# A change to a kernel

A Trainium2 kernel in Tile for eight cores. Each change is traced through the code before it is run; then its result is given, and at the end why.

## The reference

~~~python
import jax, jax.numpy as jnp
from jax import lax
import numpy as np
D_MODEL = 1024
BATCH = 1
SEQ = 2048
DEPTH = 1
CHUNK = 64
N_META = 16
META_PAD = CHUNK - N_META
MIX_WIDTH = D_MODEL
SWA_WIDTH = MIX_WIDTH // 2
GLA_WIDTH = MIX_WIDTH - SWA_WIDTH
SWA_HEAD_DIM = 64
SWA_Q_HEADS = SWA_WIDTH // SWA_HEAD_DIM
SWA_KV_HEADS = 2
SWA_GROUP = SWA_Q_HEADS // SWA_KV_HEADS
WINDOW = 128
WINDOW_CHUNKS = WINDOW // CHUNK
GLA_HEADS = 4
GLA_V_DIM = GLA_WIDTH // GLA_HEADS
GLA_K_DIM = GLA_V_DIM // 2
GLA_GATE_RANK = 16
GLA_GATE_NORMALIZER = 16.0
D_FF = -(-8 * D_MODEL // (3 * 256)) * 256
RMS_EPS = 1e-6
NEG_INF = -1e30
IN_SPLITS = (
    SWA_Q_HEADS * SWA_HEAD_DIM,
    SWA_KV_HEADS * SWA_HEAD_DIM,
    SWA_KV_HEADS * SWA_HEAD_DIM,
    GLA_HEADS * GLA_K_DIM,
    GLA_HEADS * GLA_K_DIM,
    GLA_HEADS * GLA_V_DIM,
    GLA_WIDTH,
    GLA_GATE_RANK,
)
IN_WIDTH = sum(IN_SPLITS)
kernel_name = "hymba_gla_swa_sink_hybrid"
def rms_norm(x, w):
    xf = x.astype(jnp.float32)
    y = xf * lax.rsqrt(jnp.mean(xf * xf, axis=-1, keepdims=True) + RMS_EPS)
    return (y * w.astype(jnp.float32)).astype(x.dtype)
def swa_sink_attention(q, k, v, sinks, valid):
    B, L = q.shape[0], q.shape[1]
    nc = L // CHUNK
    qb = q.reshape(B, nc, CHUNK, SWA_KV_HEADS, SWA_GROUP, SWA_HEAD_DIM)
    kb = k.reshape(B, nc, CHUNK, SWA_KV_HEADS, SWA_HEAD_DIM)
    vb = v.reshape(B, nc, CHUNK, SWA_KV_HEADS, SWA_HEAD_DIM)
    vmask = valid.reshape(nc, CHUNK)
    cidx = jnp.arange(nc)
    keys = [jnp.broadcast_to(kb[:, :1], kb.shape)]
    vals = [jnp.broadcast_to(vb[:, :1], vb.shape)]
    masks = [(cidx >= WINDOW_CHUNKS)[:, None] & vmask[0][None, :]]
    for off in range(WINDOW_CHUNKS - 1, -1, -1):
        pad = ((0, 0), (off, 0), (0, 0), (0, 0), (0, 0))
        keys.append(jnp.pad(kb, pad)[:, :nc])
        vals.append(jnp.pad(vb, pad)[:, :nc])
        masks.append(jnp.pad(vmask, ((off, 0), (0, 0)))[:nc] & (cidx >= off)[:, None])
    keys = jnp.concatenate(keys, axis=2)
    vals = jnp.concatenate(vals, axis=2)
    mask = jnp.concatenate(masks, axis=1)
    scale = SWA_HEAD_DIM ** -0.5
    s = jnp.einsum('bnqhgd,bnkhd->bnhgqk', qb, keys).astype(jnp.float32) * scale
    s = jnp.where(mask[None, :, None, None, None, :], s, NEG_INF)
    sink = sinks.astype(jnp.float32).reshape(SWA_KV_HEADS, SWA_GROUP)[None, None, :, :, None]
    m = jnp.maximum(jnp.max(s, axis=-1), sink)
    p = jnp.exp(s - m[..., None])
    denom = jnp.sum(p, axis=-1) + jnp.exp(sink - m)
    p = p / denom[..., None]
    o = jnp.einsum('bnhgqk,bnkhd->bnqhgd', p.astype(vals.dtype), vals)
    return o.reshape(B, L, SWA_Q_HEADS * SWA_HEAD_DIM)
def chunk_causal_gla(q, k, v, log_a, valid):
    B, L = q.shape[0], q.shape[1]
    nc = L // CHUNK
    vm = valid[None, :, None, None]
    k = jnp.where(vm, k.astype(jnp.float32), 0.0)
    log_a = jnp.where(vm, log_a, 0.0)
    qc = q.astype(jnp.float32).reshape(B, nc, CHUNK, GLA_HEADS, GLA_K_DIM) * (GLA_K_DIM ** -0.5)
    kc = k.reshape(B, nc, CHUNK, GLA_HEADS, GLA_K_DIM)
    vc = v.astype(jnp.float32).reshape(B, nc, CHUNK, GLA_HEADS, GLA_V_DIM)
    la = log_a.reshape(B, nc, CHUNK, GLA_HEADS, GLA_K_DIM)
    cum = jnp.cumsum(la, axis=2)
    total = cum[:, :, -1]
    kdec = kc * jnp.exp(total[:, :, None] - cum)
    U = jnp.einsum('bncht,bnchv->bnhtv', kdec, vc)
    G = jnp.exp(total)
    def step(S, inp):
        g, u = inp
        S = g[..., None] * S + u
        return S, S
    S0 = jnp.zeros((B, GLA_HEADS, GLA_K_DIM, GLA_V_DIM), jnp.float32)
    _, S_all = lax.scan(step, S0, (jnp.moveaxis(G, 1, 0), jnp.moveaxis(U, 1, 0)))
    S_all = jnp.moveaxis(S_all, 0, 1)
    o = jnp.einsum('bncht,bnhtv->bnchv', qc, S_all)
    return o.reshape(B, L, GLA_HEADS, GLA_V_DIM)
def setup_float32(seed: int = 0) -> dict:
    key = jax.random.key(0)
    ks = jax.random.split(key, 16)
    f32 = jnp.float32
    nrm = lambda k, shape, s: jax.random.normal(k, shape, f32) * s
    return {
        "x": nrm(ks[0], (BATCH, SEQ, D_MODEL), 1.0),
        "meta_tokens": nrm(ks[1], (N_META, D_MODEL), 1.0),
        "norm1_w": 1.0 + nrm(ks[2], (DEPTH, D_MODEL), 0.01),
        "w_in": nrm(ks[3], (DEPTH, D_MODEL, IN_WIDTH), D_MODEL ** -0.5),
        "gla_gate_w2": nrm(ks[4], (DEPTH, GLA_GATE_RANK, GLA_HEADS * GLA_K_DIM), GLA_GATE_RANK ** -0.5),
        "gla_gate_b": nrm(ks[5], (DEPTH, GLA_HEADS * GLA_K_DIM), 0.1),
        "gla_norm_w": 1.0 + nrm(ks[6], (DEPTH, GLA_V_DIM), 0.01),
        "swa_sinks": nrm(ks[7], (DEPTH, SWA_Q_HEADS), 0.5),
        "w_out": nrm(ks[8], (DEPTH, MIX_WIDTH, D_MODEL), MIX_WIDTH ** -0.5),
        "norm2_w": 1.0 + nrm(ks[9], (DEPTH, D_MODEL), 0.01),
        "w_gate": nrm(ks[10], (DEPTH, D_MODEL, D_FF), D_MODEL ** -0.5),
        "w_up": nrm(ks[11], (DEPTH, D_MODEL, D_FF), D_MODEL ** -0.5),
        "w_down": nrm(ks[12], (DEPTH, D_FF, D_MODEL), D_FF ** -0.5),
        "final_norm_w": 1.0 + nrm(ks[13], (D_MODEL,), 0.01),
    }
def reference_float32(x, meta_tokens, norm1_w, w_in, gla_gate_w2, gla_gate_b, gla_norm_w,
              swa_sinks, w_out, norm2_w, w_gate, w_up, w_down, final_norm_w):
    B = x.shape[0]
    meta = jnp.broadcast_to(meta_tokens[None].astype(x.dtype), (B, N_META, D_MODEL))
    h = jnp.concatenate([jnp.zeros((B, META_PAD, D_MODEL), x.dtype), meta, x], axis=1)
    L = h.shape[1]
    valid = jnp.arange(L) >= META_PAD
    bounds = np.cumsum(IN_SPLITS)[:-1].tolist()
    for l in range(DEPTH):
        hn = rms_norm(h, norm1_w[l])
        proj = hn @ w_in[l]
        sq, sk, sv, gq, gk, gv, gg, glr = jnp.split(proj, bounds, axis=-1)
        swa_out = swa_sink_attention(
            sq.reshape(B, L, SWA_Q_HEADS, SWA_HEAD_DIM),
            sk.reshape(B, L, SWA_KV_HEADS, SWA_HEAD_DIM),
            sv.reshape(B, L, SWA_KV_HEADS, SWA_HEAD_DIM),
            swa_sinks[l], valid)
        gate_logit = (glr @ gla_gate_w2[l] + gla_gate_b[l]).astype(jnp.float32)
        log_a = (jax.nn.log_sigmoid(gate_logit) / GLA_GATE_NORMALIZER).reshape(B, L, GLA_HEADS, GLA_K_DIM)
        gla_o = chunk_causal_gla(
            gq.reshape(B, L, GLA_HEADS, GLA_K_DIM),
            gk.reshape(B, L, GLA_HEADS, GLA_K_DIM),
            gv.reshape(B, L, GLA_HEADS, GLA_V_DIM),
            log_a, valid)
        gla_o = rms_norm(gla_o, gla_norm_w[l]).reshape(B, L, GLA_WIDTH).astype(hn.dtype)
        gla_out = gla_o * jax.nn.silu(gg)
        mix = jnp.concatenate([swa_out.astype(hn.dtype), gla_out], axis=-1) @ w_out[l]
        h = h + mix
        hn2 = rms_norm(h, norm2_w[l])
        h = h + (jax.nn.silu(hn2 @ w_gate[l]) * (hn2 @ w_up[l])) @ w_down[l]
    return rms_norm(h[:, META_PAD + N_META:], final_norm_w)
_drawn_inputs = setup_float32
def setup_float32(seed=0):
    import zlib
    import numpy as np
    out = dict(_drawn_inputs(seed))
    spreads = {}
    factors = {'norm1_w': 6.058,
     'gla_gate_b': 2.77,
     'gla_norm_w': 8.0,
     'swa_sinks': 8.0,
     'norm2_w': 8.0,
     'final_norm_w': 5.49}
    for name, (base, spread) in spreads.items():
        noise = np.random.default_rng([zlib.crc32(name.encode()), seed]).standard_normal(out[name].shape)
        drawn = base * np.exp(spread * noise) if base else spread * noise
        out[name] = __import__('jax').numpy.asarray(drawn.astype(out[name].dtype))
    for name, factor in factors.items():
        out[name] = (out[name] * factor).astype(out[name].dtype)
    return out
def setup_inputs():
    return {k: jnp.asarray(v).astype(jnp.bfloat16) for k, v in setup_float32(0).items()}
def reference(**inputs):
    out = reference_float32(**{k: v.astype(jnp.float32) for k, v in inputs.items()})
    return jax.tree.map(lambda v: v.astype(jnp.bfloat16), out)
~~~

## The kernel

This version passes the check below.

~~~python
import numpy as np
import ml_dtypes
import concourse.bass as bass
import concourse.tile as tile
from concourse import mybir
from concourse.libnrt import (
    PhysicalAddress,
    get_dma_mask_from_physical,
    logical_to_physical_core_id,
)
BF = mybir.dt.bfloat16
F32 = mybir.dt.float32
ACT = mybir.ActivationFunctionType
ALU = mybir.AluOpType
AX = mybir.AxisListType
ENG = mybir.EngineType
GROUPS = [list(range(8))]
EPS = 1e-6
NEG = -1e30
DFF = 2816
NFF = DFF // 128
NKV = 336
def input_shard_spec():
    return {}
def _tables():
    core = np.zeros((8, 88), np.float32)
    for r in range(8):
        core[r, 0] = NEG if r == 0 else 0.0
        for j in range(9):
            src = -1 if j == 8 else j
            core[r, 1 + j] = 1.0 if src < r else 0.0
            for i in range(8):
                core[r, 16 + 8 * j + i] = 1.0 if src < i < r else 0.0
    c = np.zeros((128, 400), np.float32)
    c[:, 0:128] = np.eye(128)
    a = np.arange(128)
    c[:, 128:256] = ((a[:, None] > a[None, :]) & (a[:, None] // 64 == a[None, :] // 64)) / 16.0
    c[:, 256:384] = 1.0
    for tt in range(2):
        for n in range(4):
            ch = 2 * tt + a // 64
            c[:, 384 + 8 * tt + n] = (ch == n) / 16.0
            c[:, 384 + 8 * tt + 4 + n] = (ch <= n) / 16.0
    return core, c.astype(ml_dtypes.bfloat16)
def kernel(tc, ins, outs):
    nc = tc.nc
    out = outs[0]
    x = ins["x"]
    w_in = ins["w_in"]
    core_np, const_np = _tables()
    core_d = nc.inline_tensor(core_np, name="core_tab")
    const_d = nc.inline_tensor(const_np, name="const_tab")
    from contextlib import ExitStack
    es = ExitStack()
    with es:
        cp = es.enter_context(tc.tile_pool(name="cp", bufs=1))
        wp = es.enter_context(tc.tile_pool(name="wp", bufs=1))
        wr = es.enter_context(tc.tile_pool(name="wr", bufs=6))
        sp = es.enter_context(tc.tile_pool(name="sp", bufs=2))
        pm = es.enter_context(tc.tile_pool(name="pm", bufs=4, space=bass.MemoryType.PSUM))
        pa = es.enter_context(tc.tile_pool(name="pa", bufs=2, space=bass.MemoryType.PSUM))
        pt = es.enter_context(tc.tile_pool(name="pt", bufs=2, space=bass.MemoryType.PSUM))
        p1 = tc.tile_pool(name="p1", bufs=1)
        ph1 = p1.__enter__()
        def mm_bank(shape, dt=F32):
            return pm.tile(shape, dt, name="mmb", tag="mmb")
        pid = nc.sync.partition_id()
        x0 = cp.tile([128, 2, 1024], BF, name="x0")
        x2 = ph1.tile([80, 1024], BF, name="x2")
        const = cp.tile([128, 400], BF, name="const")
        core = cp.tile([128, 88], F32, name="core")
        wrow = ph1.tile([1, 128], BF, name="wrow")
        n1 = ph1.tile([128, 1024], BF, name="n1")
        n2 = cp.tile([128, 1024], BF, name="n2")
        nf = cp.tile([128, 1024], BF, name="nf")
        for tt in range(2):
            nc.sync.dma_start(out=x0[:, tt, :], in_=x[0, bass.ds(pid * 256 + tt * 128, 128), :])
        nc.sync.dma_start(out=x2[16:80, :], in_=x[0, bass.ds((pid * 256 + 1984) % 2048, 64), :])
        nc.scalar.dma_start(out=n1[:], in_=ins["norm1_w"][0, :].partition_broadcast(128))
        nc.scalar.dma_start(out=const[:], in_=const_d[:, :])
        nc.scalar.dma_start(out=wrow[:], in_=ins["gla_norm_w"][:, :])
        nc.scalar.dma_start(out=x2[0:16, :], in_=ins["meta_tokens"][:, :])
        wi = w_in[0].rearrange("(k p) c -> p k c", p=128)
        wC = wp.tile([128, 8, 768], BF, name="wC", offset=0)
        wR = wp.tile([128, 8, 16], BF, name="wR", offset=12288)
        wA = wp.tile([128, 8, 768], BF, name="wA", offset=12544)
        wG = wp.tile([128, 8, 512], BF, name="wG", offset=24832)
        wQ = wp.tile([128, 8, 256], BF, name="wQ", offset=33024)
        for k0 in range(0, 8, 4):
            nc.sync.dma_start(out=wC[:, k0 : k0 + 4, :], in_=wi[:, k0 : k0 + 4, 0:768])
        nc.sync.dma_start(out=wR[:], in_=wi[:, :, 2304:2320])
        sk_bf = ph1.tile([128, 4], BF, name="sk_bf")
        sview = ins["swa_sinks"].rearrange("o (g r h) -> r o g h", g=2, r=2)
        for r_ in range(2):
            nc.gpsimd.dma_start(
                out=sk_bf[64 * r_ : 64 * r_ + 64, :].rearrange("p (g h) -> p g h", g=2),
                in_=sview[r_].to_broadcast([64, 2, 2]),
            )
        w2a = ph1.tile([17, 256], BF, name="w2a")
        nc.gpsimd.dma_start(out=w2a[0:16, :], in_=ins["gla_gate_w2"][0])
        nc.gpsimd.dma_start(out=w2a[16:17, :], in_=ins["gla_gate_b"][:, :])
        for k0 in range(0, 8, 4):
            nc.sync.dma_start(out=wA[:, k0 : k0 + 4, :], in_=wi[:, k0 : k0 + 4, 1024:1792])
        nc.sync.dma_start(out=core[:], in_=core_d[bass.ds(pid, 1), :].to_broadcast([128, 88]))
        wM = ph1.tile([128, 8, 192], BF, name="wM")
        w2m = ph1.tile([17, 128], BF, name="w2m")
        mp = pid // 4
        nc.sync.dma_start(out=wM[:, :, 0:128], in_=wi[:, :, bass.ds(mp * 128 + 1024, 128)])
        for h in range(2):
            nc.sync.dma_start(
                out=wM[:, :, 128 + 32 * h : 160 + 32 * h],
                in_=wi[:, :, bass.ds(mp * 256 + (pid % 4) * 32 + (1280 + 128 * h), 32)],
            )
        nc.sync.dma_start(out=w2m[0:16, :], in_=ins["gla_gate_w2"][0][:, bass.ds(mp * 128, 128)])
        nc.sync.dma_start(out=w2m[16:17, :], in_=ins["gla_gate_b"][:, bass.ds(mp * 128, 128)])
        nc.sync.dma_start(out=wG[:], in_=wi[:, :, 1792:2304])
        nc.sync.dma_start(out=wQ[:], in_=wi[:, :, 768:1024])
        nc.sync.dma_start(out=n2[:], in_=ins["norm2_w"][0, :].partition_broadcast(128))
        nc.sync.dma_start(out=nf[:], in_=ins["final_norm_w"][:].partition_broadcast(128))
        ident = const[:, 0:128]
        mstr = const[:, 128:256]
        ones = const[:, 256:384]
        epst = cp.tile([128, 1], F32, name="epst")
        nc.vector.memset(epst[:], EPS)
        nc.scalar.preload_act_table_set("natural_log_exp_and_others")
        wz = ph1.tile([128, 512], BF, name="wz")
        nc.vector.memset(wz[:], 0.0)
        wps0 = mm_bank([128, 512])
        def keep_warm(n):
            for _ in range(n):
                nc.tensor.matmul(wps0[:], wz[:, 0:128], wz[:], start=True, stop=True)
        warmup = tc.manual_schedule(engines={ENG.PE})
        warmup.__enter__()
        keep_warm(22)
        mhalf = cp.tile([128, 1], F32, name="mhalf")
        nc.vector.memset(mhalf[:], -0.5)
        hnT = ph1.tile([128, 8, NKV], BF, name="hnT")
        def rstd_of(cols, np_):
            v = sp.tile([128, 1], F32, name="fv", tag="fv", bufs=4)
            if len(cols) == 1:
                nc.vector.tensor_scalar(v[:np_], cols[0], EPS, None, ALU.add)
            else:
                nc.vector.scalar_tensor_tensor(v[:np_], cols[0], EPS, cols[1], ALU.add, ALU.add)
                for c in cols[2:]:
                    nc.vector.tensor_tensor(v[:np_], v[:np_], c, ALU.add)
            r = sp.tile([128, 1], F32, name="rstd", tag="rstd", bufs=4)
            nc.gpsimd.tensor_tensor(r[:np_], v[:np_], mhalf[:np_], ALU.pow)
            return r
        def meansq(src, np_, eng):
            ss = sp.tile([128, 1], F32, name="ss", tag="ss", bufs=4)
            junk = sp.tile([128, 1024], BF, name="junk", tag="junk")
            if eng == "act":
                nc.scalar.activation(junk[:np_], src, ACT.Square, scale=1.0 / 32, accum_out=ss[:np_])
            else:
                nc.vector.scalar_tensor_tensor(
                    junk[:np_], src, 1.0 / 1024, src, ALU.mult, ALU.mult, accum_out=ss[:np_]
                )
            return ss
        def norm_transpose(dst, src, r, w, np_, both, fill=0):
            xn = sp.tile([128, 1024], BF, name="xn", tag="xn")
            for h in range(2):
                cs = slice(512 * h, 512 * h + 512)
                nc.vector.scalar_tensor_tensor(xn[:np_, cs], src[:, cs], r[:np_], w[:np_, cs], ALU.mult, ALU.mult)
                ps = pt.tile([128, 8, 128], BF, name="trp", tag="trp")
                for k in range(4):
                    nc.tensor.transpose(
                        ps[:, k, :np_], xn[:np_, 512 * h + 128 * k : 512 * h + 128 * k + 128], ident[:np_, :np_]
                    )
                keep_warm(fill)
                if h and both:
                    nc.vector.tensor_copy(dst[:, 4:8, :], ps[:, 0:4, :np_])
                else:
                    nc.scalar.copy(dst[:, 4 * h : 4 * h + 4, :], ps[:, 0:4, :np_])
        for t in range(3):
            src, np_, c0 = (x0[:, t, :], 128, 80 + 128 * t) if t < 2 else (x2[:], 80, 0)
            ss = meansq(src, np_, "act")
            r = rstd_of([ss[:np_]], np_)
            norm_transpose(hnT[:, :, c0 : c0 + np_], src, r, n1, np_, t == 2, 1)
        warmup.__exit__(None, None, None)
        glrT = ph1.tile([17, NKV], BF, name="glrT")
        tc.keep_in_program_order(nc.gpsimd.memset(glrT[:], 1.0))
        kz = []
        for tt in range(2):
            t = ph1.tile([128, 2, 2, 2, 128], BF, name=f"kz{tt}")
            nc.vector.memset(t[:], 0.0)
            kz.append(t)
        kzm = ph1.tile([16, 2, 128], BF, name="kzm")
        nc.vector.memset(kzm[:], 0.0)
        kT = ph1.tile([128, 2, 2, NKV], BF, name="kT")
        nc.vector.memset(kT[:], 0.0)
        vwin = ph1.tile([128, 4, 2, 2, 128], BF, name="vwin")
        tc.keep_in_program_order(nc.gpsimd.memset(vwin[:], 0.0))
        vmeta = ph1.tile([128, 2, 128], BF, name="vmeta")
        tc.keep_in_program_order(nc.gpsimd.memset(vmeta[:], 0.0))
        gqz = ph1.tile([128, 2, 2, 256], BF, name="gqz")
        tc.keep_in_program_order(nc.gpsimd.memset(gqz[:], 0.0))
        gqd = ph1.tile([128, 2, 2, 256], BF, name="gqd")
        tc.keep_in_program_order(nc.gpsimd.memset(gqd[:], 0.0))
        pbuf = []
        for i in range(4):
            t = ph1.tile([128, 320], BF, name=f"pbuf{i}")
            tc.keep_in_program_order(nc.gpsimd.memset(t[:, 145:160], 0.0))
            pbuf.append(t)
        wcol = cp.tile([128, 1], F32, name="wcol")
        wps = pt.tile([128, 8, 128], BF, name="trp", tag="trp")
        nc.tensor.transpose(wps[:, 0, 0:1], wrow[:], ident[0:1, 0:1])
        nc.vector.tensor_copy(wcol[:], wps[:, 0, 0:1])
        gnf = wcol[:, 0:1]
        qT = ph1.tile([128, 4, 4, 64], BF, name="qT")
        la = ph1.tile([128, 3, 256], BF, name="la")
        esx = ph1.tile([128, 3, 256], F32, name="esx")
        lg = ph1.tile([128, 2, 8], F32, name="lg")
        dec = ph1.tile([128, 2, 8], F32, name="dec")
        snl = ph1.tile([128, 4], BF, name="snl")
        rcl = ph1.tile([128, 8, 4], BF, name="rcl")
        gv = ph1.tile([128, 2, 512], BF, name="gv")
        gvm = ph1.tile([16, 64], BF, name="gvm")
        snd = ph1.tile([128, 288], BF, name="snd")
        rcv = ph1.tile([128, 8, 288], BF, name="rcv")
        sloc = ph1.tile([128, 3, 2, 128], F32, name="sloc")
        slb = ph1.tile([128, 3, 2, 128], BF, name="slb")
        sg = ph1.tile([128, 4, 256], F32, name="sg")
        mixS = cp.tile([128, 4, 256], BF, name="mixS")
        mixG = cp.tile([128, 4, 256], BF, name="mixG")
        sinb = ph1.tile([128, 2, 128], BF, name="sinb")
        dg = ph1.tile([128, 2, 8, 128], BF, name="dg")
        STATES = (0, 1, 2, 3, 4, 5, 6, 8)
        U = [(n, g) for n in range(4) for g in range(2)]
        wo = wp.tile([128, 8, 1024], BF, name="wo", offset=45056)
        GB = 2
        NB = NFF // GB
        wg_t, wu_t, wd_t = [], [], []
        def load_wo():
            nc.vector.tensor_copy(wo[0:1, 0, 0:1], snl[0:1, 0:1])
            wov = ins["w_out"][0]
            for i in range(2):
                nc.sync.dma_start(
                    out=wo[:, 4 * i : 4 * i + 4, :], in_=wov[512 * i : 512 * i + 512, :].rearrange("(i p) c -> p i c", p=128)
                )
        def load_ffn():
            gv_ = ins["w_gate"][0].rearrange("(k p) c -> p k c", p=128)
            uv_ = ins["w_up"][0].rearrange("(k p) c -> p k c", p=128)
            for b in range(NB):
                for nm, lst, src in (("wg", wg_t, gv_), ("wu", wu_t, uv_)):
                    t = wr.tile([128, 8, GB * 128], BF, name=f"{nm}{b}", tag=nm)
                    if b == 0:
                        nc.vector.tensor_copy(t[0:1, 0, 0:1], snd[0:1, 0:1])
                    nc.sync.dma_start(out=t[:], in_=src[:, :, b * GB * 128 : (b + 1) * GB * 128])
                    lst.append(t)
            dv_ = ins["w_down"][0].rearrange("(k p) c -> p k c", p=128)
            for b in range(NB):
                t = wp.tile([128, GB, 1024], BF, name=f"wd{b}", offset=4096 * b)
                nc.sync.dma_start(out=t[:], in_=dv_[:, b * GB : (b + 1) * GB, :])
                wd_t.append(t)
        def proj_q(i):
            b = mm_bank([128, 512])
            for k in range(8):
                nc.tensor.matmul(b[:, 0:256], wC[:, k, 128 * i : 128 * i + 128], hnT[:, k, 80:336], start=k == 0, stop=k == 7)
            nc.scalar.mul(qT[:, :, i, :], b[:, 0:256].rearrange("p (n q) -> p n q", n=4), 0.125)
        def proj_k():
            b = mm_bank([128, 512])
            for k in range(8):
                nc.tensor.matmul(b[:, 0:NKV], wC[:, k, 512:640], hnT[:, k, :], start=k == 0, stop=k == 7)
            for g in range(2):
                o = 1 - g
                nc.vector.tensor_copy(kT[64 * g : 64 * g + 64, g, g, :], b[64 * g : 64 * g + 64, 0:NKV])
                nc.scalar.copy(kT[64 * o : 64 * o + 64, g, o, :], b[64 * g : 64 * g + 64, 0:NKV])
        st = {}
        def proj_glr():
            gp = pt.tile([128, 512], F32, name="trp", tag="trp")
            st["gp"] = gp
            for k in range(8):
                nc.tensor.matmul(gp[0:16, 0:NKV], wR[:, k, :], hnT[:, k, :], start=k == 0, stop=k == 7)
            nc.vector.tensor_copy(glrT[0:16, :], gp[0:16, 0:NKV])
        def scores(u):
            n, g = u
            s = pa.tile([128, 512], F32, name="scb", tag="scb")
            sv_ = s[:, 0:320].rearrange("p (h c) -> p h c", h=2)
            nc.vector.tensor_copy(sv_[:, :, 144], sk_bf[:, 2 * g : 2 * g + 2])
            lq = qT[:, n, 2 * g : 2 * g + 2, :].rearrange("p i q -> p (i q)")
            win = slice(16 + 64 * n, 144 + 64 * n)
            nc.tensor.matmul(s[:, 0:128], lq, kT[:, g, 0, win], start=True, stop=True)
            nc.tensor.matmul(s[:, 128:144], lq, kT[:, g, 0, 0:16], start=True, stop=True)
            nc.tensor.matmul(s[:, 160:176], lq, kT[:, g, 1, 0:16], start=True, stop=True)
            nc.tensor.matmul(s[:, 176:304], lq, kT[:, g, 1, win], start=True, stop=True)
            st[u] = s
        def row_max(u):
            n, g = u
            s = st[u]
            if n == 0:
                hal = s[:, 0:352].rearrange("p (h c) -> p h c", h=2)[:, :, 0:64]
                nc.vector.tensor_scalar(hal, hal, core[:, 0:1], None, ALU.add)
            nm = sp.tile([128, 2], F32, name="nm", tag="nm", bufs=3)
            sv_ = s[:, 0:320].rearrange("p (h c) -> p h c", h=2)
            nc.vector.tensor_reduce(nm[:], sv_[:, :, 0:145], AX.X, ALU.max, negate=True)
            st[u] = (s, nm)
        def exps(u):
            n, g = u
            s, nm = st[u]
            p = pbuf[(2 * n + g) % 4]
            den = sp.tile([128, 2], F32, name="den", tag="den", bufs=3)
            for hf in range(2):
                cs = slice(160 * hf, 160 * hf + 145)
                nc.scalar.activation(p[:, cs], s[:, cs], ACT.Exp, bias=nm[:, hf : hf + 1], accum_out=den[:, hf : hf + 1])
            st[u] = (p, den)
        def normalise(u):
            p, den = st[u]
            rd = sp.tile([128, 2], F32, name="rd", tag="rd", bufs=3)
            nc.vector.reciprocal(rd[:], den[:])
            for hf in range(2):
                cs = slice(160 * hf, 160 * hf + 145)
                nc.vector.tensor_scalar(p[:, cs], p[:, cs], rd[:, hf : hf + 1], None, ALU.mult)
        def transp(u):
            p, _ = st[u]
            pp = pt.tile([128, 8, 128], BF, name="trp", tag="trp")
            for m, c0 in enumerate((0, 176, 128)):
                nc.tensor.transpose(pp[:, m, :], p[:, c0 : c0 + 128], ident)
            pT = ph1.tile([128, 3, 128], BF, name="pT", tag="pT", bufs=8)
            if u[1] == 0:
                nc.vector.tensor_copy(pT[:], pp[:, 0:3, :])
            else:
                nc.scalar.copy(pT[:], pp[:, 0:3, :])
            st[u] = pT
        kvp = {}
        def kv_mm(t, k0):
            c0 = 80 + 128 * t
            if k0 == 0:
                kvp[t] = (mm_bank([128, 512]), mm_bank([128, 512]))
            kp, vp = kvp[t]
            for k in range(k0, k0 + 4):
                nc.tensor.matmul(kp[:, 0:256], hnT[:, k, c0 : c0 + 128], wA[:, k, 0:256], start=k == 0, stop=k == 7)
                nc.tensor.matmul(vp[:], hnT[:, k, c0 : c0 + 128], wA[:, k, 256:768], start=k == 0, stop=k == 7)
        def kv_out_v(t):
            nc.scalar.copy(gv[:, t, :], kvp[t][1][:])
        def kv_out_k(t):
            kv = kvp[t][0][:, 0:256].rearrange("p (r h d) -> p r h d", r=2, h=2)
            ev = esx[:, t, :].rearrange("p (r h d) -> p r h d", r=2, h=2)
            for par in range(2):
                for h in range(2):
                    hs = slice(64 * par, 64 * par + 64)
                    nc.vector.tensor_tensor(
                        kz[t][hs, par, h, :, 64 * h : 64 * h + 64], kv[hs, :, h, :], ev[hs, :, h, :], ALU.mult
                    )
        def state(n, meta=False):
            tt, par = n // 2, n % 2
            u = mm_bank([128, 2, 256])
            if meta:
                for h in range(2):
                    nc.tensor.matmul(u[:, 0, 128:160], kzm[:, h, :], gvm[:, 32 * h : 32 * h + 32], start=h == 0, stop=h == 1)
                nc.scalar.copy(snd[:, 256:288], u[:, 0, 128:160])
            for pr in range(2):
                for h in range(2):
                    nc.tensor.matmul(
                        u[:, pr, 0:128], kz[tt][:, par, h, pr, :], gv[:, tt, 256 * pr + 128 * h : 256 * pr + 128 * h + 128],
                        start=h == 0, stop=h == 1,
                    )
            if n == 0:
                nc.vector.tensor_copy(sloc[:, 0], u[:, :, 0:128])
                return
            for pr in range(2):
                dst = sloc[:, n, pr, :] if n < 3 else snd[:, 128 * pr : 128 * pr + 128]
                nc.vector.scalar_tensor_tensor(
                    dst, sloc[:, n - 1, pr, :], dec[:, pr, n : n + 1], u[:, pr, 0:128], ALU.mult, ALU.add
                )
        def proj_gq(pr):
            b = mm_bank([128, 512])
            for k in range(8):
                nc.tensor.matmul(
                    b[:, 0:256], wQ[:, k, 128 * pr : 128 * pr + 128], hnT[:, k, 80:336], start=k == 0, stop=k == 7
                )
            for h in range(2):
                hs = slice(64 * h, 64 * h + 64)
                nc.scalar.mul(gqz[hs, pr, h, :], b[hs, 0:256], 0.125)
        def gq_decay():
            for pr in range(2):
                for h in range(2):
                    hs = slice(64 * h, 64 * h + 64)
                    nc.gpsimd.tensor_tensor(
                        gqd[hs, pr, h, :].rearrange("p (n q) -> p n q", n=4),
                        gqz[hs, pr, h, :].rearrange("p (n q) -> p n q", n=4),
                        dec[hs, pr, 4:8].unsqueeze(2).to_broadcast([64, 4, 64]), ALU.mult,
                    )
        ggb = {}
        def proj_gg(hh):
            b = mm_bank([128, 2, 256])
            ggb[hh] = b
            for j in range(2):
                h = 2 * hh + j
                for k in range(8):
                    nc.tensor.matmul(
                        b[:, j, :], wG[:, k, 128 * h : 128 * h + 128], hnT[:, k, 80:336], start=k == 0, stop=k == 7
                    )
            e = sg[:, 2 * hh : 2 * hh + 2, :]
            nc.vector.tensor_scalar(e, b[:], -40.0, None, ALU.max)
            nc.scalar.activation(e, e, ACT.Exp, scale=-1.0)
            nc.scalar.activation(e, e, ACT.Ln, bias=1.0)
            nc.scalar.activation(e, e, ACT.Exp, scale=-1.0)
        def silu_out(hh):
            e = sg[:, 2 * hh : 2 * hh + 2, :]
            nc.vector.scalar_tensor_tensor(e, e, gnf, ggb[hh][:], ALU.mult, ALU.mult)
        def proj_v(n):
            c0, np_ = (16 + 64 * n, 128) if n < 4 else (0, 16)
            b = mm_bank([128, 512])
            for k in range(8):
                nc.tensor.matmul(b[:np_, 0:128], hnT[:, k, c0 : c0 + np_], wC[:, k, 640:768], start=k == 0, stop=k == 7)
            for h in range(2):
                src = b[:np_, 0:128].rearrange("p (g d) -> p g d", g=2)
                dst = vwin[:, n, :, h, 64 * h : 64 * h + 64] if n < 4 else vmeta[32 * h : 32 * h + 16, :, 64 * h : 64 * h + 64]
                if h == 0:
                    nc.scalar.copy(dst, src)
                else:
                    nc.vector.tensor_copy(dst, src)
        def values(n):
            ov = mm_bank([128, 512])
            for g in range(2):
                pT = st[n, g]
                og = ov[:, 128 * g : 128 * g + 128]
                nc.tensor.matmul(og, vwin[:, n, g, 0, :], pT[:, 0, :], start=True, stop=False)
                nc.tensor.matmul(og, vwin[:, n, g, 1, :], pT[:, 1, :], start=False, stop=False)
                nc.tensor.matmul(og, vmeta[:, g, :], pT[:, 2, :], start=False, stop=True)
            nc.scalar.copy(mixS[:, :, 64 * n : 64 * n + 64], ov[:, 0:256].rearrange("p (i q) -> p i q", i=4))
        gla = {}
        def gla_out(pr):
            ob = pa.tile([128, 2, 256], F32, name="scb", tag="scb")
            for n in range(4):
                qs = slice(64 * n, 64 * n + 64)
                own = slb[:, n, pr, :] if n < 3 else snd[:, 128 * pr : 128 * pr + 128]
                nc.tensor.matmul(ob[:, :, qs], own, gqz[:, pr, :, qs], start=True, stop=False)
                nc.tensor.matmul(ob[:, :, qs], sinb[:, pr, :], gqd[:, pr, :, qs], start=False, stop=True)
            osq = ph1.tile([128, 2, 256], BF, name="osq", tag="osq", bufs=2)
            nc.scalar.activation(osq[:], ob[:], ACT.Square)
            gla[pr] = (ob, osq)
        def gla_norm(pr):
            ob, osq = gla[pr]
            sb = pt.tile([128, 2, 256], F32, name="trp", tag="trp")
            nc.tensor.matmul(sb[:], ones, osq[:], start=True, stop=True)
            rr = ph1.tile([128, 2, 256], F32, name="rr", tag="rr", bufs=2)
            nc.scalar.activation(rr[:], sb[:], ACT.Ln, bias=epst[:], scale=1.0 / 128)
            nc.scalar.activation(rr[:], rr[:], ACT.Exp, scale=-0.5)
            nc.vector.tensor_tensor(rr[:], rr[:], sg[:, 2 * pr : 2 * pr + 2, :], ALU.mult)
            nc.vector.tensor_tensor(mixG[:, 2 * pr : 2 * pr + 2, :], rr[:], ob[:], ALU.mult)
        def collect(dst, src, name):
            with tc.collective(replica_groups=GROUPS, shared_outs=[dst[:]], sems=1, stream=name) as cc:
                (rs,) = cc.sems
                inc = cc.remote_dma_broadcast_einops(dst[:], src[:], remote_sem=rs, repeat="R p f -> S p R f")
                cc.wait_inc(rs, inc, acquire=[dst[:]])
        def soft_scores(n):
            scores((n, 0))
            scores((n, 1))
        def soft_max(n):
            for g in range(2):
                row_max((n, g))
                exps((n, g))
        region = tc.manual_schedule(engines={ENG.PE, ENG.Activation, ENG.DVE})
        region.__enter__()
        for i in range(4):
            proj_q(i)
        proj_k()
        proj_glr()
        kv_mm(0, 0)
        gp, kp0 = st["gp"], kvp[0][0]
        zb = pt.tile([128, 2, 256], F32, name="trp", tag="trp")
        for tt in range(2):
            nc.tensor.matmul(zb[:, tt, :], glrT[:, 80 + 128 * tt : 208 + 128 * tt], w2a[:], start=True, stop=True)
        nc.tensor.matmul(gp[0:16, 336:464], glrT[:, 0:16], w2m[:], start=True, stop=True)
        zv, zm = zb[:].rearrange("p a b -> p (a b)"), gp[0:16, 336:464]
        lsa = ph1.tile([128, 512], F32, name="lsa")
        lsm = ph1.tile([16, 128], F32, name="lsm")
        def log_parts(a, z):
            nc.scalar.activation(a[:], z, ACT.Abs)
            nc.scalar.activation(a[:], a[:], ACT.Exp, scale=-1.0)
            nc.scalar.activation(a[:], a[:], ACT.Ln, bias=1.0)
        log_parts(lsa, zv)
        soft_scores(0)
        soft_max(0)
        nc.vector.scalar_tensor_tensor(la[:, 0:2, :].rearrange("p a b -> p (a b)"), zv, 0.0, lsa[:], ALU.min, ALU.subtract)
        kv_mm(0, 4)
        for k in range(8):
            nc.tensor.matmul(kp0[0:16, 256:448], hnT[:, k, 0:16], wM[:, k, :], start=k == 0, stop=k == 7)
        log_parts(lsm, zm)
        normalise((0, 0))
        sfx = pt.tile([128, 2, 256], F32, name="trp", tag="trp")
        for tt in range(2):
            nc.tensor.matmul(sfx[:, tt, :], mstr, la[:, tt, :], start=True, stop=True)
        nc.scalar.activation(esx[:, 0:2, :], sfx[:], ACT.Exp)
        for pr in range(2):
            for tt in range(2):
                nc.tensor.matmul(
                    kp0[:, 448 + 8 * pr : 456 + 8 * pr], la[:, tt, 128 * pr : 128 * pr + 128],
                    const[:, 384 + 8 * tt : 392 + 8 * tt], start=tt == 0, stop=tt == 1,
                )
        normalise((0, 1))
        nc.vector.scalar_tensor_tensor(la[0:16, 2, 0:128], zm, 0.0, lsm[:], ALU.min, ALU.subtract)
        kv_mm(1, 0)
        nc.vector.tensor_copy(lg[:], kp0[:, 448:464].rearrange("p (a b) -> p a b", a=2))
        nc.vector.tensor_copy(snl[:, 0:2], lg[:, :, 7])
        nc.vector.tensor_tensor(snl[:, 2:4], lg[:, :, 7], snl[:, 0:2], ALU.subtract)
        collect(rcl, snl, "lg")
        kv_out_v(0)
        nc.scalar.copy(gvm[:], kp0[0:16, 384:448])
        soft_scores(1)
        load_wo()
        nc.tensor.matmul(gp[0:16, 0:128], mstr[0:16, 0:16], la[0:16, 2, 0:128], start=True, stop=True)
        nc.scalar.activation(esx[0:16, 2, 0:128], gp[0:16, 0:128], ACT.Exp)
        nc.scalar.activation(dec[:], lg[:], ACT.Exp)
        kv_out_k(0)
        for g in range(2):
            transp((0, g))
        for h in range(2):
            hs = slice(64 * h, 64 * h + 64)
            nc.vector.tensor_tensor(kzm[:, h, hs], kp0[0:16, 256 + 64 * h : 320 + 64 * h], esx[0:16, 2, hs], ALU.mult)
        soft_max(1)
        kv_mm(1, 4)
        kv_out_v(1)
        state(0, meta=True)
        normalise((1, 0))
        kv_out_k(1)
        state(1)
        normalise((1, 1))
        proj_gq(0)
        state(2)
        state(3)
        for g in range(2):
            transp((1, g))
        soft_scores(2)
        collect(rcv, snd, "st")
        load_ffn()
        for n in range(3):
            nc.gpsimd.tensor_copy(slb[:, n], sloc[:, n])
        proj_gq(1)
        gq_decay()
        soft_max(2)
        proj_v(0)
        proj_v(1)
        rT = ph1.tile([128, 2, 8], F32, name="rT")
        rTv = rcl[:].rearrange("p r a -> p a r")
        nc.vector.tensor_tensor(rT[:], rTv[:, 0:2, :], rTv[:, 2:4, :], ALU.add)
        wt = ph1.tile([128, 2, 9, 8], F32, name="wt")
        for pr in range(2):
            nc.vector.tensor_tensor(
                wt[:, pr],
                rT[:, pr, :].unsqueeze(1).to_broadcast([128, 9, 8]),
                core[:, 16:88].rearrange("p (j i) -> p j i", j=9),
                ALU.mult,
            )
        wj = ph1.tile([128, 2, 9], F32, name="wj")
        nc.vector.tensor_reduce(wj[:], wt[:], AX.X, ALU.add)
        nc.scalar.activation(wj[:], wj[:], ACT.Exp)
        for g in range(2):
            normalise((2, g))
        nc.vector.tensor_tensor(wj[:], wj[:], core[:, 1:10].unsqueeze(1).to_broadcast([128, 2, 9]), ALU.mult)
        proj_v(2)
        for g in range(2):
            transp((2, g))
        soft_scores(3)
        proj_v(3)
        soft_max(3)
        proj_v(4)
        for i, j in enumerate(STATES):
            for pr in range(2):
                eng = nc.vector if (2 * i + pr) % 3 else nc.gpsimd
                eng.tensor_scalar(dg[:, pr, i, :], ident, wj[:, pr, j : j + 1], None, ALU.mult)
        for g in range(2):
            normalise((3, g))
        proj_gg(0)
        for g in range(2):
            transp((3, g))
        proj_gg(1)
        silu_out(0)
        cmb = pa.tile([128, 512], F32, name="scb", tag="scb")
        for pr in range(2):
            for i, j in enumerate(STATES):
                src = rcv[:, j, 128 * pr : 128 * pr + 128] if j < 8 else rcv[:, 4 * pr : 4 * pr + 4, 256:288]
                nc.tensor.matmul(cmb[:, 128 * pr : 128 * pr + 128], dg[:, pr, i, :], src, start=i == 0, stop=i == 7)
        nc.scalar.copy(sinb[:], cmb[:, 0:256].rearrange("p (a b) -> p a b", a=2))
        values(0)
        values(1)
        gla_out(0)
        silu_out(1)
        gla_out(1)
        values(2)
        gla_norm(0)
        values(3)
        gla_norm(1)
        region.__exit__(None, None, None)
        tc.keep_in_program_order(nc.scalar.preload_act_table(ACT.Silu))
        p1.__exit__(None, None, None)
        ph2 = es.enter_context(tc.tile_pool(name="p2", bufs=1, reuse_waits="tile"))
        h1 = ph2.tile([128, 2, 1024], F32, name="h1")
        h2T = ph2.tile([128, 8, 256], BF, name="h2T")
        ssq = ph2.tile([128, 2, 4], F32, name="ssq")
        def square_sum(src, col, w):
            junk = sp.tile([128, 1024], BF, name="junk", tag="junk")
            nc.scalar.activation(junk[:, :w], src, ACT.Square, scale=1.0 / 32, accum_out=col)
        for tt in range(2):
            for dh in range(2):
                b = mm_bank([128, 512])
                for kt in range(8):
                    src = mixS if kt < 4 else mixG
                    nc.tensor.matmul(
                        b[:], src[:, kt % 4, 128 * tt : 128 * tt + 128], wo[:, kt, 512 * dh : 512 * dh + 512],
                        start=kt == 0, stop=kt == 7,
                    )
                sl = slice(512 * dh, 512 * dh + 512)
                nc.vector.tensor_tensor(h1[:, tt, sl], b[:], x0[:, tt, sl], ALU.add)
                square_sum(h1[:, tt, sl], ssq[:, tt, dh : dh + 1], 512)
            r = rstd_of([ssq[:, tt, i : i + 1] for i in range(2)], 128)
            norm_transpose(h2T[:, :, 128 * tt : 128 * tt + 128], h1[:, tt, :], r, n2, 128, True)
        act = ph2.tile([128, NFF, 256], BF, name="act")
        def ffn_up(f, c0, w_):
            b = mm_bank([128, 2, 256])
            bi, bo = f // GB, (f % GB) * 128
            for w, lst in ((0, wg_t), (1, wu_t)):
                for k in range(8):
                    nc.tensor.matmul(
                        b[:, w, 0:w_], lst[bi][:, k, bo : bo + 128], h2T[:, k, c0 : c0 + w_], start=k == 0, stop=k == 7
                    )
            sl_ = ph2.tile([128, 256], F32, name="sil", tag="sil", bufs=2)
            nc.scalar.activation(sl_[:, 0:w_], b[:, 0, 0:w_], ACT.Silu)
            nc.vector.tensor_tensor(act[:, f, c0 : c0 + w_], sl_[:, 0:w_], b[:, 1, 0:w_], ALU.mult)
        NSPLIT = 4
        for f in range(NSPLIT):
            ffn_up(f, 0, 128)
        for f in range(NSPLIT):
            ffn_up(f, 128, 128)
        for f in range(NSPLIT, NFF):
            ffn_up(f, 0, 256)
        fin = ph2.tile([128, 2, 1024], BF, name="fin")
        recv = [
            wp.tile([128, 8, 1024], BF, name="recv0", offset=45056),
            ph2.tile([128, 8, 1024], BF, name="recv1"),
        ]
        ov = out[0].rearrange("(r t p) d -> t p r d", r=8, t=2)
        for tt in range(2):
            fs = ph2.tile([128, 4], F32, name=f"fs{tt}")
            hn = h1[:, tt, :]
            parts = ((0, 512), (512, 512)) if tt == 0 else ((0, 512), (512, 384), (896, 128))
            for i, (d0, w) in enumerate(parts):
                b = mm_bank([128, 512])
                for f in range(NFF):
                    nc.tensor.matmul(
                        b[:, 0:w], act[:, f, 128 * tt : 128 * tt + 128], wd_t[f // GB][:, f % GB, d0 : d0 + w],
                        start=f == 0, stop=f == NFF - 1,
                    )
                sl = slice(d0, d0 + w)
                nc.vector.tensor_tensor(hn[:, sl], b[:, 0:w], hn[:, sl], ALU.add)
                square_sum(hn[:, sl], fs[:, i : i + 1], w)
                nc.vector.tensor_tensor(hn[:, sl], hn[:, sl], nf[:, sl], ALU.mult)
            r = rstd_of([fs[:, i : i + 1] for i in range(len(parts))], 128)
            nc.vector.tensor_scalar(fin[:, tt, 0:640], hn[:, 0:640], r[:], None, ALU.mult)
            nc.scalar.mul(fin[:, tt, 640:1024], hn[:, 640:1024], r[:])
            PIECES = 1 if tt == 0 else 4
            rows = 128 // PIECES
            with tc.collective(replica_groups=GROUPS, shared_outs=[recv[tt][:]], sems=PIECES, stream=f"g{tt}") as cc:
                for arm in tc.SwitchCoreId([ENG.Pool, ENG.SP], n=128):
                    rank = arm.logical % 8
                    base = arm.logical - rank
                    root = logical_to_physical_core_id(base, arm.node_id_4)
                    pa = PhysicalAddress.from_phys(root, node_id=arm.node_id_4)
                    if rank:
                        for i in range(PIECES):
                            ps_ = slice(rows * i, rows * i + rows)
                            cc.remote_dma(
                                recv[tt][ps_, rank, :], fin[ps_, tt, :], remote_sem=cc.sems[i], pid=pa.pnc,
                                routing_id=pa.rid,
                                dma_engine_mask=get_dma_mask_from_physical(int(arm) % 128, root),
                            )
                    else:
                        cc.wait_entry_barrier(synchronizes=[])
                        tot = 0
                        for r_ in range(1, 8):
                            ph = logical_to_physical_core_id(base + r_, arm.node_id_4)
                            tot += bin(get_dma_mask_from_physical(ph, root)).count("1")
                        nc.sync.dma_start(out=ov[tt, :, 0, :], in_=fin[:, tt, :])
                        for i in range(PIECES):
                            ps_ = slice(rows * i, rows * i + rows)
                            cc.wait_inc(cc.sems[i], tot, acquire=[recv[tt][ps_]])
                            nc.sync.dma_start(out=ov[tt, ps_, 1:8, :], in_=recv[tt][ps_, 1:8, :])
~~~

## The check

Each version is built for the chip and then run in the instruction-level simulator with its race detector on. The run must end, and the outputs must be finite and agree with the reference within bounds. A version can fail by a data race, a semaphore race, a deadlock, NaN or inf, wrong values, a read of memory that it has not written, or a refusal by the build. The simulator fills memory that was never written with NaN and refuses most reads of bytes that still belong to an earlier tile. Tile gives a tile its slot at its first write; tiles of one tag take their slots in the order in which the code first writes them, while other ready work may be reordered; a deadlock over slots is found when the kernel is built.

## Change 1, to the kernel above

~~~diff
--- before.py
+++ after.py
@@ -188,7 +188,7 @@
         nc.vector.memset(kzm[:], 0.0)
         kT = ph1.tile([128, 2, 2, NKV], BF, name="kT")
         nc.vector.memset(kT[:], 0.0)
-        vwin = ph1.tile([128, 4, 2, 2, 128], BF, name="vwin")
+        vwin = ph1.tile([128, 4, 640], BF, name="vwin")
         tc.keep_in_program_order(nc.gpsimd.memset(vwin[:], 0.0))
         vmeta = ph1.tile([128, 2, 128], BF, name="vmeta")
         tc.keep_in_program_order(nc.gpsimd.memset(vmeta[:], 0.0))
@@ -230,21 +230,18 @@
         GB = 2
         NB = NFF // GB
         wg_t, wu_t, wd_t = [], [], []
-        def load_wo():
-            nc.vector.tensor_copy(wo[0:1, 0, 0:1], snl[0:1, 0:1])
+        def load_wo(i):
+            nc.vector.tensor_copy(wo[0:1, 4 * i, 0:1], (snd if i else snl)[0:1, 0:1])
             wov = ins["w_out"][0]
-            for i in range(2):
-                nc.sync.dma_start(
-                    out=wo[:, 4 * i : 4 * i + 4, :], in_=wov[512 * i : 512 * i + 512, :].rearrange("(i p) c -> p i c", p=128)
-                )
+            nc.sync.dma_start(
+                out=wo[:, 4 * i : 4 * i + 4, :], in_=wov[512 * i : 512 * i + 512, :].rearrange("(i p) c -> p i c", p=128)
+            )
         def load_ffn():
             gv_ = ins["w_gate"][0].rearrange("(k p) c -> p k c", p=128)
             uv_ = ins["w_up"][0].rearrange("(k p) c -> p k c", p=128)
             for b in range(NB):
                 for nm, lst, src in (("wg", wg_t, gv_), ("wu", wu_t, uv_)):
                     t = wr.tile([128, 8, GB * 128], BF, name=f"{nm}{b}", tag=nm)
-                    if b == 0:
-                        nc.vector.tensor_copy(t[0:1, 0, 0:1], snd[0:1, 0:1])
                     nc.sync.dma_start(out=t[:], in_=src[:, :, b * GB * 128 : (b + 1) * GB * 128])
                     lst.append(t)
             dv_ = ins["w_down"][0].rearrange("(k p) c -> p k c", p=128)
@@ -272,18 +269,21 @@
             for k in range(8):
                 nc.tensor.matmul(gp[0:16, 0:NKV], wR[:, k, :], hnT[:, k, :], start=k == 0, stop=k == 7)
             nc.vector.tensor_copy(glrT[0:16, :], gp[0:16, 0:NKV])
+        def sinks(n):
+            for g in range(2):
+                s = pa.tile([128, 512], F32, name="scb", tag="scb")
+                sv_ = s[:, 0:320].rearrange("p (h c) -> p h c", h=2)
+                nc.vector.tensor_copy(sv_[:, :, 144], sk_bf[:, 2 * g : 2 * g + 2])
+                st[n, g] = s
         def scores(u):
             n, g = u
-            s = pa.tile([128, 512], F32, name="scb", tag="scb")
-            sv_ = s[:, 0:320].rearrange("p (h c) -> p h c", h=2)
-            nc.vector.tensor_copy(sv_[:, :, 144], sk_bf[:, 2 * g : 2 * g + 2])
+            s = st[u]
             lq = qT[:, n, 2 * g : 2 * g + 2, :].rearrange("p i q -> p (i q)")
             win = slice(16 + 64 * n, 144 + 64 * n)
             nc.tensor.matmul(s[:, 0:128], lq, kT[:, g, 0, win], start=True, stop=True)
             nc.tensor.matmul(s[:, 128:144], lq, kT[:, g, 0, 0:16], start=True, stop=True)
             nc.tensor.matmul(s[:, 160:176], lq, kT[:, g, 1, 0:16], start=True, stop=True)
             nc.tensor.matmul(s[:, 176:304], lq, kT[:, g, 1, win], start=True, stop=True)
-            st[u] = s
         def row_max(u):
             n, g = u
             s = st[u]
@@ -344,16 +344,16 @@
         def state(n, meta=False):
             tt, par = n // 2, n % 2
             u = mm_bank([128, 2, 256])
-            if meta:
-                for h in range(2):
-                    nc.tensor.matmul(u[:, 0, 128:160], kzm[:, h, :], gvm[:, 32 * h : 32 * h + 32], start=h == 0, stop=h == 1)
-                nc.scalar.copy(snd[:, 256:288], u[:, 0, 128:160])
             for pr in range(2):
                 for h in range(2):
                     nc.tensor.matmul(
                         u[:, pr, 0:128], kz[tt][:, par, h, pr, :], gv[:, tt, 256 * pr + 128 * h : 256 * pr + 128 * h + 128],
                         start=h == 0, stop=h == 1,
                     )
+            if meta:
+                for h in range(2):
+                    nc.tensor.matmul(u[:, 0, 128:160], kzm[:, h, :], gvm[:, 32 * h : 32 * h + 32], start=h == 0, stop=h == 1)
+                nc.scalar.copy(snd[:, 256:288], u[:, 0, 128:160])
             if n == 0:
                 nc.vector.tensor_copy(sloc[:, 0], u[:, :, 0:128])
                 return
@@ -403,20 +403,21 @@
             b = mm_bank([128, 512])
             for k in range(8):
                 nc.tensor.matmul(b[:np_, 0:128], hnT[:, k, c0 : c0 + np_], wC[:, k, 640:768], start=k == 0, stop=k == 7)
-            for h in range(2):
-                src = b[:np_, 0:128].rearrange("p (g d) -> p g d", g=2)
-                dst = vwin[:, n, :, h, 64 * h : 64 * h + 64] if n < 4 else vmeta[32 * h : 32 * h + 16, :, 64 * h : 64 * h + 64]
-                if h == 0:
-                    nc.scalar.copy(dst, src)
-                else:
-                    nc.vector.tensor_copy(dst, src)
+            src = b[:np_, 0:128].rearrange("p (g d) -> p g d", g=2)
+            if n < 4:
+                dst = vwin[:, n, :].rearrange("p (h x) -> p h x", h=2)[:, :, 0:256]
+                dst = dst.rearrange("p h (g d) -> p h g d", g=2)[:, :, :, 0:64]
+                nc.scalar.copy(dst, src.unsqueeze(1).to_broadcast([128, 2, 2, 64]))
+            else:
+                nc.scalar.copy(vmeta[0:16, :, 0:64], src)
+                nc.vector.tensor_copy(vmeta[32:48, :, 64:128], src)
         def values(n):
             ov = mm_bank([128, 512])
             for g in range(2):
                 pT = st[n, g]
                 og = ov[:, 128 * g : 128 * g + 128]
-                nc.tensor.matmul(og, vwin[:, n, g, 0, :], pT[:, 0, :], start=True, stop=False)
-                nc.tensor.matmul(og, vwin[:, n, g, 1, :], pT[:, 1, :], start=False, stop=False)
+                nc.tensor.matmul(og, vwin[:, n, 128 * g : 128 * g + 128], pT[:, 0, :], start=True, stop=False)
+                nc.tensor.matmul(og, vwin[:, n, 256 + 128 * g : 384 + 128 * g], pT[:, 1, :], start=False, stop=False)
                 nc.tensor.matmul(og, vmeta[:, g, :], pT[:, 2, :], start=False, stop=True)
             nc.scalar.copy(mixS[:, :, 64 * n : 64 * n + 64], ov[:, 0:256].rearrange("p (i q) -> p i q", i=4))
         gla = {}
@@ -471,6 +472,7 @@
             nc.scalar.activation(a[:], a[:], ACT.Exp, scale=-1.0)
             nc.scalar.activation(a[:], a[:], ACT.Ln, bias=1.0)
         log_parts(lsa, zv)
+        sinks(0)
         soft_scores(0)
         soft_max(0)
         nc.vector.scalar_tensor_tensor(la[:, 0:2, :].rearrange("p a b -> p (a b)"), zv, 0.0, lsa[:], ALU.min, ALU.subtract)
@@ -498,8 +500,9 @@
         collect(rcl, snl, "lg")
         kv_out_v(0)
         nc.scalar.copy(gvm[:], kp0[0:16, 384:448])
+        sinks(1)
         soft_scores(1)
-        load_wo()
+        load_wo(0)
         nc.tensor.matmul(gp[0:16, 0:128], mstr[0:16, 0:16], la[0:16, 2, 0:128], start=True, stop=True)
         nc.scalar.activation(esx[0:16, 2, 0:128], gp[0:16, 0:128], ACT.Exp)
         nc.scalar.activation(dec[:], lg[:], ACT.Exp)
@@ -512,11 +515,12 @@
         soft_max(1)
         kv_mm(1, 4)
         kv_out_v(1)
-        state(0, meta=True)
         normalise((1, 0))
         kv_out_k(1)
+        normalise((1, 1))
+        sinks(2)
+        state(0, meta=True)
         state(1)
-        normalise((1, 1))
         proj_gq(0)
         state(2)
         state(3)
@@ -524,14 +528,10 @@
             transp((1, g))
         soft_scores(2)
         collect(rcv, snd, "st")
+        load_wo(1)
         load_ffn()
         for n in range(3):
             nc.gpsimd.tensor_copy(slb[:, n], sloc[:, n])
-        proj_gq(1)
-        gq_decay()
-        soft_max(2)
-        proj_v(0)
-        proj_v(1)
         rT = ph1.tile([128, 2, 8], F32, name="rT")
         rTv = rcl[:].rearrange("p r a -> p a r")
         nc.vector.tensor_tensor(rT[:], rTv[:, 0:2, :], rTv[:, 2:4, :], ALU.add)
@@ -546,42 +546,48 @@
         wj = ph1.tile([128, 2, 9], F32, name="wj")
         nc.vector.tensor_reduce(wj[:], wt[:], AX.X, ALU.add)
         nc.scalar.activation(wj[:], wj[:], ACT.Exp)
-        for g in range(2):
-            normalise((2, g))
+        proj_gq(1)
+        gq_decay()
+        soft_max(2)
         nc.vector.tensor_tensor(wj[:], wj[:], core[:, 1:10].unsqueeze(1).to_broadcast([128, 2, 9]), ALU.mult)
-        proj_v(2)
-        for g in range(2):
-            transp((2, g))
-        soft_scores(3)
-        proj_v(3)
-        soft_max(3)
-        proj_v(4)
         for i, j in enumerate(STATES):
             for pr in range(2):
                 eng = nc.vector if (2 * i + pr) % 3 else nc.gpsimd
                 eng.tensor_scalar(dg[:, pr, i, :], ident, wj[:, pr, j : j + 1], None, ALU.mult)
+        proj_v(0)
+        proj_v(1)
         for g in range(2):
-            normalise((3, g))
+            normalise((2, g))
+        sinks(3)
+        proj_v(2)
+        proj_v(3)
+        for g in range(2):
+            transp((2, g))
+        soft_scores(3)
         proj_gg(0)
-        for g in range(2):
-            transp((3, g))
-        proj_gg(1)
-        silu_out(0)
-        cmb = pa.tile([128, 512], F32, name="scb", tag="scb")
+        soft_max(3)
+        proj_v(4)
+        cmb = mm_bank([128, 512])
         for pr in range(2):
             for i, j in enumerate(STATES):
                 src = rcv[:, j, 128 * pr : 128 * pr + 128] if j < 8 else rcv[:, 4 * pr : 4 * pr + 4, 256:288]
                 nc.tensor.matmul(cmb[:, 128 * pr : 128 * pr + 128], dg[:, pr, i, :], src, start=i == 0, stop=i == 7)
         nc.scalar.copy(sinb[:], cmb[:, 0:256].rearrange("p (a b) -> p a b", a=2))
+        for g in range(2):
+            normalise((3, g))
+        silu_out(0)
+        proj_gg(1)
+        gla_out(0)
+        gla_out(1)
+        silu_out(1)
+        for g in range(2):
+            transp((3, g))
         values(0)
+        gla_norm(0)
         values(1)
-        gla_out(0)
-        silu_out(1)
-        gla_out(1)
         values(2)
-        gla_norm(0)
+        gla_norm(1)
         values(3)
-        gla_norm(1)
         region.__exit__(None, None, None)
         tc.keep_in_program_order(nc.scalar.preload_act_table(ACT.Silu))
         p1.__exit__(None, None, None)
~~~

### Trace

1. Hunks in order.
   - `vwin` becomes `[128, 4, 640]`.
   - `load_wo(i)` is split in two, with guard writes into `wo[0:1, 4*i, 0:1]`. The `b == 0` guard in `load_ffn` goes.
   - `sinks(n)` takes over the first write of tag `scb`, and `scores` reads `st[u]`.
   - `state` runs the meta matmuls last.
   - `proj_v` writes both halves in one ACT copy, and `values` has new slices.
   - The schedule changes: `sinks` calls are added, `normalise((1, 1))` moves ahead of the states, and the `rT`/`wt`/`wj` block and the `dg` loop move up.
   - `cmb` moves from `scb` to `mmb`. `gla_out` moves ahead of `transp((3, g))`, and `gla_norm` is interleaved with `values`.

2. Does the new `vwin` layout put zeros and data where `values` reads them? `"p (h x) -> p h x", h=2` over 640 gives x = 320. `[:, :, 0:256]` split into g, d = 2, 128 and cut to `0:64` writes columns 320h + 128g + 0..63, which are 0–63, 128–191, 320–383 and 448–511.
   - The h=0 read `128 * g : 128 * g + 128` gives 0–127 and 128–255: data, then zeros.
   - The h=1 read `256 + 128 * g : 384 + 128 * g` gives 256–383 (zeros 256–319, data 320–383) and 384–511 (zeros 384–447, data 448–511).

   These are the old operands. The zeros come from `nc.gpsimd.memset(vwin[:], 0.0)` over the whole tile, and no column read lies above 511.

3. Is the copy legal? It is an ACT read of PSUM fp32, with `unsqueeze(1).to_broadcast([128, 2, 2, 64])` giving a zero step on h. The destination is bf16 in SBUF with partitions on dim 0 and three later dims. ScalarE may read PSUM, and only dim 0 carries partitions. For n = 4 the two copies to `vmeta[0:16, :, 0:64]` and `vmeta[32:48, :, 64:128]` equal the old h = 0 and h = 1.

4. Space: `vwin` grows from 4096 to 5120 bytes per partition. Does the first phase still fit?
   - `wp`: `recv0` ends at 45056 + 16384 = 61440.
   - `wr`: 2 tags × 6 × 4096 = 49152.
   - `cp`: 4096 + 800 + 352 + 2048 + 2048 + 3·32 + 2048 + 2048 = 13536.
   - `sp`: 3·128 + 4096 + 4096 + 3·96 = 8864.
   - `ph1`, first part: `x2` 2048, `wrow` 256, `n1` 2048, `sk_bf` 32, `w2a` 512, `wM` 3072, `w2m` 256, `wz` 1024, `hnT` 5376, `glrT` 672, `kz` 4096, `kzm` 512, `kT` 2688, `vwin` 5120, `vmeta` 512, `gqz` and `gqd` 4096, `pbuf` 2560. Sum 34880.
   - `ph1`, second part: `qT` 2048, `la` 1536, `esx` 3072, `lg`, `dec`, `snl` and `rcl` 224, `gv` 2048, `gvm` 128, `snd` 576, `rcv` 4608, `sloc` 3072, `slb` 1536, `sg` 4096, `sinb` 512, `dg` 4096. Running sum 62432.
   - `ph1`, rest: `pT` 6144, `osq` 2048, `rr` 4096, `lsa` 2048, `lsm` 512, `rT` 64, `wt` 576, `wj` 96. Sum 78016.

   The total is 211008. The Trainium skill's SBUF page gives about 208 KiB usable, which leaves about 1,800. It fits, narrowly; any small constants the builder places are not printed. `ph2` (about 46 KB) is smaller than `ph1`.

5. Guards. `load_wo(1)` copies `snd[0:1, 0:1]` on DVE after `state(3)` wrote it, so the bytes exist. The DMA then overwrites `wo[:, 4:8]`, a tracked write after write. Did the removed `wg`/`wu` guard carry correctness? It wrote one element that the DMA then overwrote, and `wr` is a pool of its own with no earlier tile, so only timing was held. Block 6 of `wg` needs a slot freed by the FFN, which needs `wo`. The release cannot be placed before the FFN matmuls, and these come after the `wo` loads, so no SP cycle is visible.

6. `scb`, two slots. `sinks(0)` takes both. `sinks(1)` waits on `exps((0, g))`, which precede it. `sinks(2)` sits after `soft_max(1)`, and `sinks(3)` after `soft_max(2)`. ACT reaches those exps without needing anything later on DVE: `exps((1, 1))` needs only `row_max((1, 1))`, earlier on DVE. `gla_out(0)` and `gla_out(1)` take the slots after `soft_max(3)`. `cmb` no longer sits there, so both `ob` tiles are live until their `gla_norm` with no third claimant.

7. Do the sink columns survive the matmuls? `sv_[:, :, 144]` is columns 144 and 304. The matmuls write 0–127, 128–143, 160–175 and 176–303. By the PSUM page a `start` clears bits, not data. `row_max` and `exps` read 0–144 and 160–304, all written. `st[n, g] = s` uses the same tuple key as `st[u]`, and each n reaches `sinks` before `scores`, with no earlier value still wanted.

8. `state(0)`: could the later `start` on columns 128–159 spoil the finished sums? Both groups are closed by `stop` and nothing accumulates afterwards, so clearing bits is harmless. ACT's copy and DVE's `sloc` copy touch one bank, and Tile serialises same-bank pairs of two engines within a tile. `kzm` and `gvm` are written earlier.

9. `mmb`, four slots. `kp0`, `vp0`, `kp1` and `vp1` are all read before `state(0)` in code (`kv_out_k(1)` now precedes it). Then come u0, u1, gq0, u2, u3, gq1, v0–v3, gg0, v4, cmb, gg1 and ov0–ov3. The tightest trip is gg0, v4, cmb, gg1: gg0 lives until `silu_out(0)`, while v4 and cmb are freed by ACT/DVE copies that precede. ov0 comes after `silu_out(1)`. No bank waits on code behind its own user.

10. Moved `rT` block: DVE now waits for `rcl` earlier. Every core's `collect(rcl, ...)` and `collect(rcv, ...)` precede it, and their sources need no later DVE work, so no core starves another. `wj` goes Exp, then mask multiply, then `dg`, in that order. `cmb` follows `dg` and `rcv`.

11. Tail order. `gla_out` needs `slb`, `snd`, `sinb`, `gqz` and `gqd`, all written earlier in code. `gla_norm(0)` needs `silu_out(0)`, and `gla_norm(1)` needs `silu_out(1)`; both come before. `transp((3, g))` follows `normalise((3, g))`. `den` and `rd` with 3 buffers: `den(3,1)` reuses `den(2,0)`, read by `normalise((2, 0))` before `soft_max(3)`. `pbuf` 2 and 3 are transposed at `transp((1, g))`, well before `exps((3, g))`. The tag `trp` keeps two slots, each drained by a copy or Ln ahead of the next claimant.

12. Weighing: no fault is met on the printed lines. The riskiest new access is the h = 1 slice `256 + 128 * g : 384 + 128 * g`, closed by data starting at 320 + 128g over zeros from the full memset. The remaining risk is the space margin of about 1,800 bytes and unseen scheduling of the unguarded DMAs. The forecast is that the version passes.

Verdict before the run: it passes the check (chance of passing: 88 in 100).

### Result

The version passed the check.

## Why change 1 passed

A near version gave wrong values:

~~~text
AssertionError: relative error 9.154910e-01 > 2e-2
assert 0.9154909716557992 < 0.02
~~~

From that version to this one:

~~~diff
--- before.py
+++ after.py
@@ -580,4 +580,5 @@
         gla_out(0)
         gla_out(1)
+        silu_out(1)
         for g in range(2):
             transp((3, g))
~~~

The easiest place to break is the rewritten tail. `proj_gg(1)` leaves only the sigmoid of the gate in `sg[:, 2:4, :]`. It gets there by the chain `ALU.max` with -40.0, `ACT.Exp`, `ACT.Ln`, `ACT.Exp`. `silu_out(1)` must then multiply that by `gnf` and `ggb[1]` before `gla_norm(1)` reads `sg[:, 2 * pr : 2 * pr + 2, :]` into `mixG`.

The change moves `proj_gg(1)`, `gla_out(1)` and `gla_norm(1)` around that call. It puts `silu_out(1)`, which stood before `gla_out(1)`, after it, and keeps it ahead of `gla_norm(1)`.

The near version differs only by lacking that line. Nothing is unwritten there: `sg` holds finite sigmoids and the `gla_norm(1)` read is legal. `mixG[:, 2:4, :]` therefore lacks the gate projection and the `gla_norm_w` factor, where the reference has `gla_o * jax.nn.silu(gg)` after `rms_norm`. The run ended with "relative error 9.154910e-01 > 2e-2", wrong values with no race or stall.

The deciding rule comes from the code: Tile orders the accesses that are written, but it cannot supply an omitted in-place multiply. The missing arithmetic would be wrong on a chip too (not run).

The trace in hindsight. Step 11 decided it: "`gla_norm(1)` needs `silu_out(1)`; both come before" names the exact order whose loss gave the near version's error. The forecast's final step chose the `vwin` h = 1 slice as riskiest. Its columns recount correctly (data 320–383 and 448–511, zeros 256–319 and 384–447), but the supplied near run tests the gate multiply instead.

The space sum recounts to 211008 of about 212,800 bytes, about 1,800 left. It leaned on the page's approximate 208 KiB, and the pass settles that it fits. Step 5 reasoned about SP scheduling without a printed schedule; the pass settles that the build found no deadlock after the `wg`/`wu` guards went.

To carry over. When a schedule is reordered around a tile finished by in-place steps, list every step between its first write and its final read, and check that each is still called, in order, for every index, because a skipped one can stay finite and raise no hazard.
